# A change to a kernel

A Trainium2 kernel in raw Bass. Each change is traced through the code before it is run; then its result is given, and at the end why.

## The inputs

From the reference program:

~~~python
D_MODEL = 1024
BATCH = 1
SEQ = 256
DEPTH = 2
CHUNK = 64
N_A_LAYERS = DEPTH // 2
N_B_LAYERS = DEPTH - N_A_LAYERS
MIX_WIDTH = D_MODEL
MEM_TOKENS = 256
MEM_HEADS = 4
MEM_WIDTH = D_MODEL // 4
MEM_HEAD_DIM = MEM_WIDTH // MEM_HEADS
A_WIDTH = MIX_WIDTH - MEM_WIDTH
A_HEADS = 4
A_HEAD_DIM = A_WIDTH // A_HEADS
A_CONV = 4
B_HEAD_DIM = 64
B_HEADS = A_WIDTH // B_HEAD_DIM
B_WIDTH = B_HEADS * B_HEAD_DIM
BAND_CHUNKS = 9
BAND = BAND_CHUNKS * CHUNK
KV_PAD = BAND - CHUNK
MAX_REL = 128
REL_SIZE = MAX_REL + CHUNK
D_FF = ((8 * D_MODEL // 3 + 127) // 128) * 128
FFN_CONV = 3
A_IN = 4 * A_WIDTH + 2 * A_HEADS + MEM_WIDTH
B_IN = B_WIDTH + MEM_WIDTH
EPS = 1e-6
GRID_W = 64
CTX_LEN = 256
NA_HEADS = 8
NA_HEAD_DIM = 64
NA_WIDTH = NA_HEADS * NA_HEAD_DIM
NA_KH = 8
NA_KW = 16
HG_HEADS = 4
HG_KEY_DIM = 128
HG_VAL_DIM = 128
HG_KEY = HG_HEADS * HG_KEY_DIM
HG_VAL = HG_HEADS * HG_VAL_DIM
HG_CHUNK = 32
D_FF_2 = 2816
CONV_W = 3
N_EVEN = (DEPTH + 1) // 2
N_ODD = DEPTH // 2
def setup_inputs(seed=0):
    out = dict(first_inputs(seed))
    for name, value in second_inputs(seed + 1).items():
        if name != "x":
            out[name + "_2"] = value
    return out
def setup_inputs(seed=0):
    import zlib
    import numpy as np
    out = dict(_drawn_inputs(seed))
    spreads = {}
    factors = {'a_conv_b': 6.293,
     'ffn_conv_b': 3.687,
     'norm_mix_w_2': 4.556,
     'norm_ffn_w_2': 5.873,
     'na_rpb_2': 8.0,
     'hg_lb_logits_2': 8.0,
     'hg_norm_w_2': 8.0,
     'od_conv_b_2': 64.0,
     'ffn_conv_b_2': 8.0,
     'final_norm_w_2': 8.228}
    for name, (base, spread) in spreads.items():
        noise = np.random.default_rng([zlib.crc32(name.encode()), seed]).standard_normal(out[name].shape)
        drawn = base * np.exp(spread * noise) if base else spread * noise
        out[name] = __import__('jax').numpy.asarray(drawn.astype(out[name].dtype))
    for name, factor in factors.items():
        out[name] = (out[name] * factor).astype(out[name].dtype)
    return out
~~~

## The kernel

This version passes the check below. Parts that the changes do not touch are left out, as marked.

~~~python
import concourse.bass as bass
from concourse import mybir
from contextlib import ExitStack
FP = mybir.dt.float32
FR = mybir.dt.float32r
U32 = mybir.dt.uint32
ACT = mybir.ActivationFunctionType
ALU = mybir.AluOpType
AXX = mybir.AxisListType.X
P = 128
D = 1024
KB = D // P
T = 256
# ... lines 14 to 17 left out
NEG = -1e30
MH, MD = 4, 192
BH = 12
HGH = 4
# ... lines 22 to 28 stand in the diff
    for n, name in enumerate(order):
        if name == "ada":
            out.append((f"{prefix}{order[:n].count(name)}", 1, "ada", None))
# ... lines 32 to 38 stand in the diff
STREAM = [
    ("mk0", 1, "fm", "ctx"), ("mv0", 1, "tm", "ctx"),
    ("a_qm", 1, "fm", "lat"), *beside(A_BESIDE, None), ("a_qk", 4, "fm", "lat"), ("a_o", 3, "fm", "lat"),
    ("ada_a", 8, "ada", None), ("mk1", 1, "fm", "ctx"), ("mv1", 1, "tm", "ctx"), ("a_out", 4, "fm", "mix"), ("ffn0", 3 * NI, "ffn", "lat"),
    ("kv_k0", 1, "fm", "lat"), ("b_qm", 1, "fm", "lat2"), *beside(B_BESIDE, "ada_b"),
    ("b_out2", 2, "fm", "mix"), ("ffn1", 3 * NI, "ffn", "lat"),
    ("e_ff0", 1, "fm2", "both"), ("e_fb0", 1, "fm2", "both"), ("e_hq0", 1, "fm", "lat"), ("e_hi0", 1, "tm2", "both"),
    ("e_ff1", 1, "fm2", "both"), ("ada_h0", 3, "ada", None),
    ("e_hg0", 1, "fm", "lat"), ("e_hq1", 1, "fm", "lat"), ("ada_h1", 3, "ada", None),
    ("e_fb1", 1, "fm2", "both"), ("ada_h2", 3, "ada", None),
# ... lines 49 to 55 stand in the diff
class Job:
    def __init__(self, unit, kind, half, src, number, banked):
        self.unit, self.kind, self.half, self.src = unit, kind, half, src
        self.number, self.banked = number, banked
def plan():
    jobs, unit, number, banked, last, ada, seen, split = {}, 0, 0, 0, [], {}, 0, [0]
    for name, units, kind, src in STREAM:
        out = []
        if kind == "ada":
            ada[name] = seen
            seen += units
        for u in range(units):
            for half in range(2 if kind.endswith("2") else 1):
                fills = kind != "ada" and not (kind == "ffn" and ffn_kind(u) == "down")
                out.append(Job(unit + u, kind, half, src, number, banked if fills else None))
                number += kind != "ada"
                banked += fills
            last.append(number)
            split.append(split[-1] + (kind != "ada"))
        jobs[name] = out
        unit += units
    return jobs, unit, last, ada, split
# ... lines 78 to 81 left out
JOBS, NU, LAST, ADA, SPLIT = plan()
JOBS["b_out"] = JOBS["b_out0"] + JOBS["b_out1"] + JOBS["b_out2"]
B_BEGUN = {n: (6, 7, 0, 1, 2, 3, 4) for n in range(2)}
MODS = [(n, j) for n in ADA for j in JOBS[n]]
# ... lines 86 to 91 left out
H_ADA = ADA["ada_h0"]
def pieces_beside(order, prefix):
    out = {}
    for n, name in enumerate(order):
# ... lines 96 to 107 stand in the diff
               ("fin_w2", 8), ("a_conv", 60), ("a_head", 6), ("ffn_conv", 4 * NI * 8), ("od_conv", 32),
               ("ada_b", 96), ("hg_lb", 16), ("hg_w", 4), ("cc", 16), ("gate_b", 8)]:
    VECS[_n] = (_at, _w)
# ... lines 111 to 119 left out
def build(nc, io, out):
    JN = JOBS
    with ExitStack() as ctx:
# ... lines 123 to 210 left out
        hg = area(7168, HGH, T)
# ... lines 212 to 240 left out
        L = [psum("L0"), psum("L1")]
        Dn = [psum(f"D{i}") for i in range(4)]
        M0 = psum("M0")
        N0 = psum("N0")
        ident = cn("ident")
        m_rows = M0[:, T:512]
        ada_row = sb("ada_row", [P, T])
        m_cols = M0[:, 0:192].rearrange("p (a b) -> p a b", b=2)
        def tile(h, qb, q, k, w, v, mix, bufs, bias=None, needs=None):
            pr = (h % 2) * 64
            return dict(w=w, pr=pr, qb=qb, mix=mix + h // 2, bias=bias, v=v, p=bufs[0], needs=needs,
# ... lines 252 to 261 left out
        T_A = memory_tiles(0, qm, (a_p, a_t), "a_qm")
        T_B = memory_tiles(1, bqm, (b_p, b_t), "b_qm") + \
            [tile(h, qb, bq, lambda p, c, w: bk[p, c, 0:w], P * (qb + 1),
                  [bv[:, kb, h * 64:h * 64 + 64] for kb in range(qb + 1)], 0, (b_p, b_t),
                  band[:, h, P * qb:P * qb + P * (qb + 1)].unsqueeze(1), f"b_q{h // 4}")
             for h, qb in paired(BH)]
        T_N = [tile(h, qb, nq, lambda p, c, w: nk[c][p, 0:w], 512,
                    [nv[:, kb, h * 64:h * 64 + 64] for kb in range(4)], 0, (n_p, n_t),
# ... lines 270 to 276 stand in the diff
        unit_hi = sem("unit_hi")
        job_done, job_evac = sem("job_done"), sem("job_evac")
        out_done = sem("out_done")
        dve_step, act_step = sem("dve_step"), sem("act_step")
        R = {n: sem(n) for n in (
            "ones_set", "sc_clear", "cc_ready", "rows_clear", "ada_out", "ada_turned", "ctx_hi", "ctx_lo", "sq_done", "ss_done", "rv_done", "rs_done", "t_done",
            "h_hi_done", "h_lo_done", "rs_turn", "ctx_t", "sg_done", "v1_done", "rs1_done", "x_ready", "mod_ready", "q_silu", "o_sig",
# ... lines 284 to 289 left out
        MIX = {"memA": 2, "ml": 4, "memB": 6, "B": 12, "hg": 16, "na": 20, "od": 24}
# ... lines 291 to 305 left out
        def _(sp):
            for v in range(RING):
                sp.dma_start(raw[v][:], io["units"][v]).then_inc(raw_full[v], 16)
            whole = NU // RING
            with sp.Fori(1, whole) as g:
                for r in range(RING):
                    sp.wait_ge(raw_used[r], g)
                    sp.dma_start(raw[r][:], io["units"][bass.ds(RING * g + r, 1)].rearrange("a p n -> (a p) n")) \
                        .then_inc(raw_full[r], 16)
            for v in range(whole * RING, NU):
                sp.wait_ge(*used(v - RING))
                sp.dma_start(raw[v % RING][:], io["units"][v]).then_inc(raw_full[v % RING], 16)
# ... lines 318 to 322 left out
        def _(gp):
# ... lines 324 to 335 left out
            gp.wait_ge(R["at_o"], len(T_A) + 8)
# ... lines 337 to 339 left out
            gp.wait_ge(R["mix_lo_done"], MIX["hg"])
            gp.dma_start(nbias, io["nax"]).then_inc(ld["nbias"], 16)
        @block.scalar
        def _(act):
# ... lines 344 to 350 left out
            def rows_out():
                name, j = MODS[copied[0]]
                if copied[0] % 4 == 3:
# ... lines 354 to 356 left out
                    A.activation(ada_row[:], m_rows, ACT.Copy).then_inc(R["ada_out"], 1)
# ... lines 358 to 401 left out
            def attention(tl, t0, g0, banks, beside={}, after={}, extra={}):
                pairs = len(tl) // 2
                SB_, PT_, OB = banks
                for s in range(pairs + 3):
                    if s < pairs:
                        for i in (2 * s, 2 * s + 1):
                            a, g = tl[i], t0 + i
                            act.wait_ge(R["at_max"], g + 1)
                            if g >= 4:
                                act.wait_ge(R["at_tp"], g - 3)
                            A.activation(a["p"][g % 4][:, 0:a["w"]], SB_[g % len(SB_)][:, 0:a["w"]], ACT.Exp,
                                         bias=small[g % 4][:, 0:1], scale=1.0 if a["bias"] is None else -1.0,
                                         accum_out=small[g % 4][:, 1:2]) \
                                .then_inc(R["at_exp"], 1)
                    for i in (2 * s, 2 * s + 1):
                        kind, j = beside.get(i, (None, None))
                        if kind == "ada":
                            rows_out()
                        elif kind == "part":
                            upto(j[3])
                        elif kind == 0:
                            upto(j.unit + 2)
                        if i in extra:
                            extra[i]()
                        kind, j = beside.get(i - 2, (None, None))
                        if kind == 1 and j in after:
                            act.wait_ge(job_evac, j.banked + 1)
                            after[j]()
                    if 0 <= s - 2 < pairs and s % 2:
                        gg = (s - 2) // 2
                        act.wait_ge(R["at_o"], t0 + 4 * gg + 4)
                        A.activation(mix_hi[:, tl[4 * gg]["mix"], :], OB[(g0 + gg) % 2], ACT.Copy) \
                            .then_inc(R["mix_hi_done"], 1)
                    if 0 <= s - 1 < pairs:
                        a, g = tl[2 * s - 2], t0 + 2 * s - 2
                        w = a["w"]
                        if g >= 2:
                            act.wait_ge(R["at_o"], g)
                        if w <= T:
                            act.wait_ge(R["at_tp"], g + 2)
                            A.activation(a["t"][:, :, 0:w], Dn[2][:].rearrange("p (a b) -> p a b", b=T)[:, :, 0:w], ACT.Copy) \
                                .then_inc(R["at_pt"], 2)
                        else:
                            for c in range(2):
                                act.wait_ge(R["at_tp"], g + c + 1)
                                A.activation(a["t"][c], PT_[c], ACT.Copy).then_inc(R["at_pt"], 1)
# ... lines 448 to 491 left out
            A.activation(h_hi[:, :, T:512], t[:], ACT.Copy).then_inc(R["ctx_hi"], 1)
# ... lines 493 to 511 left out
            attention(T_A, 0, 0, NARROW, BESIDE_A, {JOBS[f"a_qk{n}"][0]: (lambda n=n: q_silu(n, None)) for n in range(2)})
# ... lines 513 to 525 left out
            for h in range(MH + 1):
# ... lines 527 to 534 left out
                if h:
# ... lines 536 to 539 left out
                    A.activation(m_sq[:, 0, :], Dn[2][:, 0:T], ACT.Square).then_inc(R["ml_sq"], 1)
                    A.activation(m_sq[pr:pr + 64, 1, :], Dn[2][pr:pr + 64, T:512], ACT.Square) \
# ... lines 542 to 579 left out
            A.activation(lb[:, 0:2], lb[:, 0:2], ACT.Exp).then_inc(R["lb_exp"], 1)
            def ctx_hi(k):
                act.wait_ge(R["mod_ready"], 1)
# ... lines 583 to 589 stand in the diff
                square(x, n)
                rows_hi(lambda k: vc("ffn_g", KB + k), n)
            jobs("b_out", b_rows)
# ... lines 593 to 613 left out
            for e in range(2 * HGH + 2):
# ... lines 615 to 618 left out
                if 0 < e <= 2 * HGH:
# ... lines 620 to 622 left out
                    A.activation(s_kt.rearrange("p a b -> p (a b)"), Dn[1][:], ACT.Copy).then_inc(R["hg_kdt"], 1)
# ... lines 624 to 636 left out
                if e == 2 * HGH:
                    upto(JOBS["e_nq"][0].unit + 1)
# ... lines 639 to 644 left out
                if e == 3:
                    of("e_hg0")
                    silu(hg[:, 0:2, :])
# ... lines 648 to 653 left out
                if e == 6:
                    of("e_hg1")
                    silu(hg[:, 2:4, :])
                if e >= 2 and e % 2 == 0:
                    h = e // 2 - 1
                    act.wait_ge(R["hg_o"], e)
                    A.activation(hf[1][:, h, 0:T], N0[:, 0:T], ACT.Copy).then_inc(R["hg_sq"], 1)
                    A.activation(hf[0][:, h, 0:T], N0[:, 0:T], ACT.Square).then_inc(R["hg_sq"], 1)
# ... lines 662 to 664 left out
                    A.activation(rs[:], var[:], ACT.Sqrt).then_inc(R["hg_rs"], 1)
                    act.wait_ge(R["hg_h"], h + 1)
                    A.activation(mix_hi[:, 4 + h, :], hf[0][:, h, T:512], ACT.Copy).then_inc(R["mix_hi_done"], 1)
# ... lines 668 to 674 stand in the diff
            apply(lambda k: mod[:, 0, 24 + k, 0:1])
            ffn("ffn2", 2, ACT.Gelu)
            stat(x, ffn_parts(2))
            act.wait_ge(R["mod_ready"], 3)
# ... lines 679 to 695 left out
        def _(dve):
# ... lines 697 to 712 left out
            def bank(j):
                return L[j.banked % 2]
# ... lines 715 to 723 left out
            def stat(dim=D):
                dve.wait_ge(R["ss_done"], stats[0] + 1)
                stats[0] += 1
                step(V.tensor_scalar(var[:], N0[:, 0:T], 1.0 / dim, EPS, ALU.mult, ALU.add))
# ... lines 728 to 773 left out
            def attention(tl, t0, g0, mixbase, banks, beside={}, evac=None, after={}):
                pairs = len(tl) // 2
                SB_, PT_, OB = banks
                for s in range(pairs + 2):
                    fillers = [(i, *beside.get(i, (None, None))) for i in (2 * s, 2 * s + 1)]
                    if s < pairs:
                        for i in (2 * s, 2 * s + 1):
                            a, g = tl[i], t0 + i
                            dve.wait_ge(R["at_sc"], g + 1)
                            b = SB_[g % len(SB_)][:, 0:a["w"]]
                            if a["bias"] is None:
                                V.tensor_reduce(small[g % 4][:, 0:1], b, AXX, ALU.max, negate=True) \
                                    .then_inc(R["at_max"], 1)
                            else:
                                b = b.rearrange("p (a b) -> p a b", b=a["bias"].shape[-1])
                                V.tensor_tensor_reduce(b, b, a["bias"], -1.0, 3e38, ALU.add, ALU.min,
                                                       small[g % 4][:, 0:1]).then_inc(R["at_max"], 1)
                        for i in (2 * s, 2 * s + 1):
                            a, g = tl[i], t0 + i
                            dve.wait_ge(R["at_exp"], g + 1)
                            step(V.reciprocal(small[g % 4][:, 2:3], small[g % 4][:, 1:2]))
                            sync()
                            p = a["p"][g % 4][:, 0:a["w"]]
                            V.tensor_scalar(p, p, small[g % 4][:, 2:3], None, ALU.mult).then_inc(R["at_nrm"], 1)
                    for i, kind, j in fillers:
                        if kind == "part":
                            upto(j[3])
                        elif kind == 0:
                            upto(j.unit + 2)
                    for i, kind, j in fillers:
                        if kind == 1:
                            dve.wait_ge(job_done, j.number + 1)
                            evac[j](bank(j)).then_inc(job_evac, 1)
                        if i in after:
                            after[i]()
                    if 0 <= s - 2 < pairs and s % 2:
                        gg = (s - 2) // 2
                        m = tl[4 * gg]["mix"]
                        dve.wait_ge(R["mix_hi_done"], mixbase + gg + 1)
                        V.tensor_tensor(mix_lo[:, m, :], OB[(g0 + gg) % 2], mix_hi[:, m, :].bitcast(FP),
                                        ALU.subtract).then_inc(R["mix_lo_done"], 1)
# ... lines 815 to 829 left out
            def ffn(name, f, offsets, gate=None, scaled=True, g=None):
# ... lines 831 to 893 left out
                for n in range(4):
# ... lines 895 to 898 left out
                    if gate is None:
                        dst = x[:, 2 * n:2 * n + 2, :]
                        part = f_y if n % 2 else f_g
                        step(V.tensor_tensor(part, pair(Dn[n][:]), over_rows(rs[:]), ALU.mult))
                        sync()
                        V.tensor_tensor(dst, dst, part, ALU.add).then_inc(R["x_ready"], 1)
# ... lines 905 to 921 left out
            dve.wait_ge(R["ctx_hi"], 1)
# ... lines 923 to 964 left out
            def gate_columns():
# ... lines 966 to 972 left out
                V.memset(m_rows, 0.0).then_inc(R["rows_clear"], 1)
# ... lines 974 to 977 left out
            attention(T_A, 0, 0, 0, NARROW, BESIDE_A, stores, {2: gate_bias})
# ... lines 979 to 987 left out
            def weight_logs(h):
                dve.wait_ge(R["ml_s"], h + 1)
                step(V.tensor_copy(m_em[h % 2], Dn[1][:, T:512]))
                step(V.tensor_scalar(m_arg[:, 0:T], Dn[1][:, 0:T], g_col[:, 0, h:h + 1], 0.0, ALU.add, ALU.min))
                V.tensor_scalar(m_arg[:, T:T + P], Dn[1][:, P:T], g_col[:, 1, h:h + 1], 0.0, ALU.add, ALU.min) \
                    .then_inc(R["ml_arg"], 1)
            def weigh(h):
                dve.wait_ge(R["ml_mask"], 2 * h + 2)
                V.scalar_tensor_tensor(m_p, Dn[0][:, 0:384], MD ** -0.5, m_e, ALU.mult, ALU.mult) \
                    .then_inc(R["ml_p"], 1)
            def numerator(h):
# ... lines 999 to 1003 left out
                step(V.scalar_tensor_tensor(m_d, Dn[3][:, 0:T], -1.0, m_em[h % 2], ALU.mult, ALU.max))
                sync()
                step(V.scalar_tensor_tensor(m_d, Dn[3][:, 0:T], 1.0, m_d, ALU.mult, ALU.max))
# ... lines 1007 to 1009 left out
                step(V.scalar_tensor_tensor(ao[:, full, :], Dn[2][:, 0:T], vc("a_head", full), ao[:, full, :],
                                            ALU.mult, ALU.mult))
                step(V.scalar_tensor_tensor(ao[hp, half, :], Dn[2][hp, T:512], vc("a_head", half)[hp],
                                            ao[hp, half, :], ALU.mult, ALU.mult))
            def variance(h):
                dve.wait_ge(R["ml_ss"], h + 1)
                sync()
                V.scalar_tensor_tensor(m_v[:, h, :], N0[:, 0:T], 1.0 / MD, m_d2, ALU.mult, ALU.add) \
# ... lines 1018 to 1042 left out
            for i in range(2):
                b3 = slice(3 * i, 3 * i + 3)
                dve.wait_ge(R["ml_h"], 4 * i + 4)
                dve.wait_ge(R["mix_hi_done"], MIX["memA"] + i + 1)
                V.tensor_tensor(mix_lo[:, b3, :], m_hm[:, b3, :], mix_hi[:, b3, :].bitcast(FP), ALU.subtract) \
                    .then_inc(R["mix_lo_done"], 1)
            def modulation(layer, c0, c1, ready, gains, fin=None):
                dve.wait_ge(R["ada_turned"], 6 * layer + c1 // 8)
                bias = vc("ada_b", 48 * layer + c0, c1 - c0).unsqueeze(2).to_broadcast([P, c1 - c0, 2])
                step(V.tensor_tensor(mod[:, layer, c0:c1, :], m_cols[:, 48 * layer + c0:48 * layer + c1, :], bias, ALU.add))
                sync()
                for slot, blk, c, name, at in gains:
                    step(V.scalar_tensor_tensor(gain[:, slot, :], mod[:, layer, blk:blk + KB, c], 1.0,
                                                vc(name, at, KB), ALU.add, ALU.mult))
                sync()
                if fin is not None:
                    step(V.tensor_tensor(gain[:, fin, :], gain[:, fin, :], vc("fin_g", 0, KB), ALU.mult))
                    sync()
                V.tensor_copy(mod_mark[:], ones[:, 0:1]).then_inc(R["mod_ready"], 1)
                dve.wait_ge(R["mod_ready"], ready)
            jobs("mk1", to_mkv(1, 0))
            stat()
            modulation(0, 0, 16, 1, [(0, 8, 1, "mix_w2", 0), (1, 8, 0, "mix_w2", 0)], fin=1)
# ... lines 1066 to 1086 left out
            step(V.tensor_copy(rs_col[:], Dn[2][:, 0:2]))
# ... lines 1088 to 1099 left out
            def ctx_rows(k):
                if k >= 2:
                    c = k - 2
                    dve.wait_ge(R["h_hi_done"], rounded[0] + c + 1)
                    V.scalar_tensor_tensor(h_lo[:, c, T:512], ctx_t[c % 2], mod[:, 0, c, 1:2],
                                           h_hi[:, c, T:512].bitcast(FP), ALU.add, ALU.subtract).then_inc(R["h_lo_done"], 1)
                    dve.wait_ge(R["h_lo_done"], rounded[0] + c + 1)
                if k < KB:
                    dve.wait_ge(ld["ctx"], 32)
                    dve.wait_ge(R["rs_done"], 2)
                    V.scalar_tensor_tensor(ctx_t[k % 2], ctxx[:, k, :], gain[:, 0, k:k + 1], rs2, ALU.mult, ALU.mult) \
# ... lines 1111 to 1117 stand in the diff
            residual("b_out", g=lambda k: vc("ffn_g", KB + k))
            ffn("ffn1", 1, CAUSAL3, scaled=False)
            dve.wait_ge(R["lb_exp"], 1)
            step(V.tensor_tensor(lb[:, 3], lb[:, 0], lb[:, 1], ALU.add))
            sync()
            step(V.reciprocal(lb[:, 3], lb[:, 3]))
            sync()
# ... lines 1125 to 1131 stand in the diff
            sync()
            step(V.scalar_tensor_tensor(var[:], N0[:, T:512], 1.0 / D, v1, ALU.mult, ALU.add))
            sync()
# ... lines 1135 to 1164 left out
            def mask(e):
# ... lines 1166 to 1168 left out
                V.copy_predicated(s_am[e % 2], chunk_mask[e % 2].bitcast(U32), Dn[0][:, 0:T]) \
                    .then_inc(R["hg_am"], 1)
            def decays(e):
                d = e % 2
                dve.wait_ge(R["hg_g"], e + 1)
                order = (lambda ap: ap[:, ::-1]) if d else (lambda ap: ap)
                V.tensor_tensor_scan(order(s_b[d]), order(resets[d]), order(s_b[d]), 0.0, ALU.mult, ALU.add) \
# ... lines 1176 to 1179 left out
                end = c3[:, :, 0:1] if d else c3[:, :, CH - 1:CH]
                cend = s_b[d][:, T:T + 1] if d else s_b[d][:, 511:512]
                step(V.tensor_tensor(s_bd[d][:, 0:T].rearrange("p (c n) -> p c n", n=CH),
                                     end.to_broadcast([P, NCH, CH]), c3, ALU.subtract))
                V.tensor_tensor(s_bd[d][:, T:512], cend.to_broadcast([P, T]), s_b[d][:, T:512], ALU.subtract) \
                    .then_inc(R["hg_bd"], 1)
            def states(e):
# ... lines 1187 to 1190 left out
                step(V.tensor_copy(s_st[:, chunks[0], :], Dn[1][:, 0:P]))
                sync()
                for a, b in zip(chunks[:-1], chunks[1:]):
                    ins = V.scalar_tensor_tensor(s_st[:, b, :], s_st[:, a, :], s_dec[e % 2][:, a:a + 1],
                                                 Dn[2 + a // 4][:, (a % 4) * P:(a % 4) * P + P], ALU.mult, ALU.add)
# ... lines 1196 to 1209 left out
            for n in range(2):
# ... lines 1211 to 1213 left out
                homes[JOBS[f"e_hg{n}"][0]] = hg[:, 2 * n:2 * n + 2, :]
# ... lines 1215 to 1226 left out
            for i in range(1, passes + 3):
                if i < passes:
                    forget(i)
                if i >= 4 and i % 2 == 0:
# ... lines 1231 to 1236 left out
                    V.tensor_tensor(hf[0][:, h, T:512], hf[1][:, h, 0:T], hg[:, h, :], ALU.mult) \
# ... lines 1238 to 1244 left out
                if i >= 4 and i % 2 == 0:
                    dve.wait_ge(R["mix_hi_done"], MIX["B"] + h + 1)
                    V.tensor_tensor(mix_lo[:, 4 + h, :], hf[0][:, h, T:512], mix_hi[:, 4 + h, :].bitcast(FP),
                                    ALU.subtract).then_inc(R["mix_lo_done"], 1)
                if i >= 3 and i % 2:
                    h = (i - 3) // 2
                    dve.wait_ge(R["hg_ss"], h + 1)
                    step(V.tensor_scalar(var[:], N0[:, T:512], 1.0 / P, EPS, ALU.mult, ALU.add))
# ... lines 1253 to 1259 left out
                    upto(H_BESIDE[i][-1].unit)
                if i == passes:
                    upto(JOBS["e_nq"][1].unit)
# ... lines 1263 to 1275 stand in the diff
            apply(lambda k: gain[:, 2, k:k + 1], shift=lambda k: mod[:, 0, 24 + k, 0:1])
            ffn("ffn2", 2, CENTRED3, lambda k: mod[:, 0, 40 + k, 0:1])
            stat()
# ... lines 1279 to 1284 left out
            def short_conv(n):
                dve.wait_ge(job_evac, JOBS["o_cu"][2 * n + 1].banked + 1)
                at = VECS["od_conv"][0] + 8 * n
                if n:
                    dve.wait_ge(R["mix_lo_done"], MIX["na"] + n)
# ... lines 1290 to 1293 left out
            def short_lo(n):
                dve.wait_ge(R["mix_hi_done"], MIX["na"] + n + 1)
                V.tensor_tensor(mix_lo[:, 2 * n:2 * n + 2, :], ocv, mix_hi[:, 2 * n:2 * n + 2, :].bitcast(FP),
                                ALU.subtract).then_inc(R["mix_lo_done"], 1)
            for n, j in enumerate(JOBS["o_cu"]):
# ... lines 1299 to 1304 left out
                elif n:
# ... lines 1306 to 1314 left out
        def _(pe):
# ... lines 1316 to 1321 left out
            def job(j, first=False, h_base=None, mixed=None, parts=(0, 1), order=range(KB), mid=None, begin=True, end=True):
                s = j.unit % RING
                w = [r[s][:].rearrange("p (k n) -> p k n", n=256) for r in (whi, wlo)]
                rows = (mix_hi, mix_lo) if j.src == "mix" else (h_hi, h_lo)
                c0, cw = {"lat": (0, T), "lat2": (T, T), "mix": (0, T), "ctx": (T, T), "both": (0, 512)}[j.src]
                if 0 in parts and begin:
                    pe.wait_ge(*used(j.unit))
                    if j.banked >= 2:
                        pe.wait_ge(job_evac, j.banked - 1)
                b = L[j.banked % 2]
                halves = (0,) if j.kind == "fm2" else parts
                def product(part, k, start, stop):
                    if j.kind in ("fm", "ffn"):
                        dst = b[:, part * T:part * T + T]
                        W = [q[:, k, part * P:part * P + P] for q in w]
                        H = [q[:, k, c0:c0 + cw] for q in rows]
                    elif j.kind == "fm2":
                        dst = b[:]
                        W = [q[:, k, j.half * P:j.half * P + P] for q in w]
                        H = [q[:, k, :] for q in rows]
                    else:
                        dst = b[:, part * 256:part * 256 + 256]
                        at = (c0 if j.kind == "tm" else j.half * T) + part * P
                        W = [q[:, k, at:at + P] for q in rows]
                        H = [q[:, k, :] for q in w]
                    return mm3(dst, W, H, start, stop)
                if first:
                    for n, k in enumerate(order):
                        if h_base is not None:
                            pe.wait_ge(R["h_lo_done"], h_base + k + 1)
                        if mixed is not None:
                            pe.wait_ge(R["mix_lo_done"], mixed(k))
                        for part in halves:
                            ins = product(part, k, begin and n == 0 and part == 0, end and n == len(order) - 1)
                        if mid and n == 5:
                            mid()
                else:
                    for part in halves:
                        for k in range(KB):
                            ins = product(part, k, k == 0, k == KB - 1)
                if 1 in parts and end:
                    ins.then_inc(job_done, 1)
            def jobs(name, fresh=False, after={}, mixed=None, order=range(KB), mid=None, begun={}):
                for n, j in enumerate(JOBS[name]):
                    rest = [k for k in order if k not in begun.get(n, ())]
                    job(j, n in begun or n == 0 and (fresh or mixed is not None), h_in[0] if fresh else None, mixed,
                        order=rest, mid=mid, begin=n not in begun)
# ... lines 1369 to 1372 left out
            def turn(n):
                pe.wait_ge(R["ada_out"], n + 1)
                for c in range(2):
                    ins = mm(m_cols[:, 8 * n + c:8 * n + 8:2, :], ada_row[:, c * P:c * P + P], cn("fold"), start=True, stop=True)
                ins.then_inc(R["ada_turned"], 1)
            def modulate(n, first=False):
                v, u = MODS[n][1].unit, n % 4
                if u == 0 and not first:
                    turn(n // 4 - 1)
                pe.wait_ge(raw_full[v % RING], 16 * (v // RING + 1))
                for i in range(2):
                    for g in range(4):
                        k = 2 * g + i
                        ins = mm(m_rows[32 * g:32 * g + 8, :], sc[:, k, 6 - 2 * u:14 - 2 * u],
                                 raw[v % RING][:, k * 256:k * 256 + 256], start=i == 0 and u == 0, stop=i == 1 and u == 3)
                ins.then_inc(raw_used[v % RING], 1)
            def sums(i):
                pe.wait_ge(R["sq_done"], 4 * stats[0] + i + 1)
                for k in (2 * i, 2 * i + 1):
                    ins = mm(N0[:, 0:T], ones[:, 0:P], sq[:, k, :], start=k == 0, stop=k == KB - 1)
# ... lines 1393 to 1401 left out
            def residual(name, mixed, order=range(KB), late=False, begun={}):
                if name == "e_out":
                    pe.wait_ge(R["mix_lo_done"], MIX["na"])
                jobs(name, after={1: lambda: sums(0), 2: lambda: sums(1)}, mixed=mixed, order=order, begun=begun)
                if not late:
                    last_sums()
            def attention(tl, t0, g0, mixbase, banks, beside={}, after={}, mixed=None):
                pairs = len(tl) // 2
                SB_, PT_, OB = banks
                for s in range(pairs + 2):
# ... lines 1412 to 1417 left out
                                pe.wait_ge(job_evac, stored(a["needs"]))
                            mm(SB_[g % len(SB_)][:, 0:a["w"]], a["q"], a["k"], start=True, stop=True) \
                                .then_inc(R["at_sc"], 1)
# ... lines 1421 to 1427 stand in the diff
                            job(j, parts=(kind,))
                        if i in after:
                            after[i]()
# ... lines 1431 to 1454 left out
            def boundary_sums(i):
                pe.wait_ge(R["sq_done"], 4 * stats[0] + i + 1)
                for k in (2 * i, 2 * i + 1):
                    mm(N0[:, 0:T], ones[:, 0:P], sq[:, k, :], start=k == 0, stop=k == KB - 1, skip_group_check=True)
                pe.wait_ge(R["sg_done"], 2 * i + 2)
                for k in (2 * i, 2 * i + 1):
                    ins = mm(N0[:, T:512], ones[:, 0:P], sg[:, k, :], start=False, stop=k == KB - 1, skip_group_check=True)
# ... lines 1462 to 1464 left out
            def ffn(name, f, mid=None, behind=sums):
                jl = JOBS[name]
                j0, u0, b0 = jl[0].number, jl[0].unit, jl[0].banked
                def chunk(r, i, which):
# ... lines 1469 to 1471 left out
                    b = L[(b0 + which) % 2]
                    w = [q[s][:].rearrange("p (k n) -> p k n", n=256) for q in (whi, wlo)]
                    for part in range(2):
                        for k in range(KB):
                            ins = mm3(b[:, part * T:part * T + T], [q[:, k, part * P:part * P + P] for q in w],
                                      [q[:, k, 0:T] for q in (h_hi, h_lo)], k == 0, k == KB - 1)
                    ins.then_inc(job_done, 1)
                def down(r, i, first=False):
# ... lines 1480 to 1483 left out
                    for kt in range(2):
                        for c in range(KB):
                            ins = mm3(Dn[c // 2][:, (c % 2) * T:(c % 2) * T + T],
# ... lines 1487 to 1490 left out
                def last_down():
# ... lines 1492 to 1495 left out
                    for c in range(KB):
                        for kt in range(2):
                            ins = mm3(Dn[c // 2][:, (c % 2) * T:(c % 2) * T + T],
# ... lines 1499 to 1505 left out
                job(jl[0], True, h_in[0], mid=mid)
                h_in[0] += KB
                for j in jl[1:4]:
                    job(j)
# ... lines 1510 to 1543 left out
            attention(T_A, 0, 0, 0, NARROW, BESIDE_A, {4: gate_transposes})
# ... lines 1545 to 1550 left out
            job(JOBS["a_o"][0])
            def scores(h):
# ... lines 1553 to 1555 left out
                mm(Dn[1][:, 0:T], sel, g_row[0:4, 4, :], start=True, stop=True)
                mm(Dn[1][:, T:512], sel, g_row[0:4, 5, :], start=True, stop=True)
                for sb_, (c, w) in enumerate(((0, T), (T, P))):
                    q0 = T - w
                    mm(Dn[0][:, c:c + w], ak[:, full, sb_ * P:sb_ * P + P], aq[:, full, q0:T],
                       start=True, stop=False)
                    ins = mm(Dn[0][:, c:c + w], ak[hp, half, sb_ * P:sb_ * P + P], aq[hp, half, q0:T],
# ... lines 1563 to 1571 left out
            pe.wait_ge(R["mix_lo_done"], MIX["memA"])
            scores(0)
            job(JOBS["a_o"][1])
            for h in range(MH):
# ... lines 1576 to 1582 left out
                weighted(Dn[2][:, 0:T], lambda s: av[:, s, full * P:full * P + P])
                weighted(Dn[2][hp, T:512], lambda s: av[:, s, half * P + pr:half * P + pr + 64])
                weighted(Dn[3][:, 0:T], lambda s: ones[:, 0:P]).then_inc(R["ml_num"], 1)
                if h < 2:
                    job(JOBS["a_o"][2], parts=(h,))
                pe.wait_ge(R["ml_sq"], 2 * h + 2)
                mm(N0[:, 0:T], ones[:, 0:P], m_sq[:, 0, :], start=True, stop=False)
                mm(N0[:, 0:T], ones[hp, 0:P], m_sq[hp, 1, :], start=False, stop=True).then_inc(R["ml_ss"], 1)
                modulate(2 * h, h == 0)
                modulate(2 * h + 1)
            turn(1)
# ... lines 1594 to 1597 left out
            residual("a_out", lambda k: MIX["memA"] + (k // 3 + 1 if k < 6 else 0), [6, 7, 0, 1, 2, 3, 4, 5], late=True)
# ... lines 1599 to 1602 left out
            for tb in range(2):
                ins = mm(Dn[2][:, tb:tb + 1], rs[0:1, tb * P:tb * P + P], ones[0:1, 0:1], start=True, stop=True)
            ins.then_inc(R["rs_turn"], 1)
# ... lines 1606 to 1618 stand in the diff
            jobs("e_hi0")
            def head_sums(h):
                pe.wait_ge(R["hg_sq"], 2 * h + 2)
                mm(N0[:, T:512], ones[:, 0:P], hf[0][:, h, 0:T], start=True, stop=True).then_inc(R["hg_ss"], 1)
            for e in range(2 * HGH):
                h, d = e // 2, e % 2
                pe.wait_ge(R["hg_kd"], e + 1)
                for tb in range(2):
                    mm(Dn[0][:, tb * P:tb * P + P], s_k[d][:, tb * P:tb * P + P], s_q[d][:, tb * P:tb * P + P],
                       start=True, stop=True)
                for b in range(4):
                    ins = nc.tensor.transpose(Dn[1][:, b * P:b * P + P], s_bd[d][:, b * P:b * P + P], ident)
                ins.then_inc(R["hg_att"], 1)
                modulate(H_ADA + 3 * e, e == 0)
                job(H_BESIDE[e][0])
# ... lines 1634 to 1640 left out
                for tb in range(2):
                    mm(Dn[1][:, 0:P], s_kt[:, 2 + tb, :], hv[:, 2 + tb, h * P:h * P + P], start=tb == 0,
                       stop=tb == 1)
                for tb in range(2):
                    ins = mm(Dn[2 + tb][:], s_kt[:, tb, :], s_vb[:, tb, :], start=True, stop=True)
                ins.then_inc(R["hg_u"], 1)
                modulate(H_ADA + 3 * e + 1)
                if len(H_BESIDE[e]) == 2:
                    job(H_BESIDE[e][1])
# ... lines 1650 to 1653 left out
                for tb in range(2):
                    mm(N0[:, tb * P:tb * P + P], hv[:, tb, h * P:h * P + P], s_am[d][:, tb * P:tb * P + P],
                       start=d == 0 and tb == 0, stop=False, skip_group_check=True)
                for c in range(NCH):
                    ins = mm(N0[:, c * CH:c * CH + CH], s_st[:, c, :], s_q[d][:, c * CH:c * CH + CH],
                             start=False, stop=d == 1 and c == NCH - 1, skip_group_check=True)
                ins.then_inc(R["hg_o"], 1)
                modulate(H_ADA + 3 * e + 2)
            job(JOBS["e_nq"][0])
# ... lines 1663 to 1672 stand in the diff
            jobs("o_cu")
            residual("o_out", lambda k: MIX["na"] + k // 2 + 1)
            ffn("ffn3", 3)
def kernel(**inputs):
    import numpy as np
    import concourse.bacc as bacc
    from concourse.bass_utils import run_bass_kernel_spmd as run
    a = {k: np.asarray(v) for k, v in inputs.items()}
    def rows(m):
        return np.ascontiguousarray(m.T.reshape(KB, P, -1).transpose(1, 0, 2))
    def cols(v):
        v = v.reshape(v.shape[:-1] + (-1, P))
        return np.moveaxis(v, -1, 0)
    def units(w):
        n = w.shape[1] // 256
        return w.reshape(KB, P, n, 256).transpose(2, 1, 0, 3).reshape(n, P, 2048)
    def ffn_units(first, second, down):
        g, u = units(first), units(second)
        d = down.reshape(NI, 2, P, D).transpose(0, 2, 1, 3).reshape(NI, P, 2048)
# ... lines 1692 to 1694 left out
        return np.stack(out + [d[NI - 1]])
    wa, e, o = a["a_w_in"][0], a["ev_w_in_2"][0], a["od_w_in_2"][0]
    ev = [units(e[:, 512 * i:512 * i + 512]) for i in range(8)]
    oc, ou = units(o[:, D:2 * D]), units(o[:, 2 * D:])
    mem_kv = [units(a["mem_w_kv"][l]) for l in range(2)]
# ... lines 1700 to 1711 stand in the diff
        units(wa[:, 3080:]), units(wa[:, 1536:2304]), units(wa[:, :1536]), units(wa[:, 2304:3072]), ada[0][:8], mem_kv[1],
        units(a["a_w_out"][0]),
# ... lines 1714 to 1722 stand in the diff
    ]
    def taps(w, b, order):
        return np.concatenate([cols(w[list(order)]).transpose(0, 2, 1), cols(b)[:, :, None]], axis=2)
# ... lines 1726 to 1728 left out
    parts = {
        "mix_g": cols(a["norm_mix_g"]), "ffn_g": cols(a["norm_ffn_g"]), "kv_g": cols(a["kv_norm_g"]),
        "fin_g": cols(a["final_g"]), "mix_w2": cols(a["norm_mix_w_2"]), "ffn_w2": cols(a["norm_ffn_w_2"]),
# ... lines 1732 to 1734 left out
        "ffn_conv": np.stack(ffn_taps, 1),
        "od_conv": taps(a["od_conv_w_2"][0], a["od_conv_b_2"][0], CENTRED),
        "ada_b": cols(a["ada_b_2"]), "hg_lb": cols(a["hg_lb_logits_2"]), "hg_w": cols(a["hg_norm_w_2"][0]),
        "cc": cols(np.stack([a["c_2"][0], a["c_ctx_2"]])).transpose(0, 2, 1),
        "gate_b": np.broadcast_to(a["a_gate_b"][0], (P, 8)),
    }
    vecs = np.concatenate([parts[n].reshape(P, -1) for n in VECS], axis=1)
    i = np.arange(P)
    q, k = i[:, None], i[None, :]
    same = (q // CH) == (k // CH)
    f32 = np.float32
    scan_f, scan_b = np.ones((P, 512), f32), np.ones((P, 512), f32)
# ... lines 1747 to 1751 left out
    start = np.clip(c - 8, 0, 48)[:, None]
    cc = np.arange(64)[None, :]
    consts = {
        "ident": np.eye(P, dtype=f32), "causal": (q <= k).astype(f32),
        "m_f": np.tile((same & (q <= k)).astype(f32), (1, 2)), "m_b": np.tile((same & (q >= k)).astype(f32), (1, 2)),
        "scan_f": scan_f, "scan_b": scan_b, "row4": (i[:, None] // CH == np.arange(4)[None]).astype(f32),
        "fold": (i[:, None] % 32 == np.arange(8)[None]).astype(f32),
    }
    cons = np.concatenate([consts[n] for n in CONS], axis=1)
    hcons = np.concatenate([consts[n] for n in HCONS], axis=1)
    relx = np.pad(a["b_rel_bias"][0][:, ::-1], ((0, 0), (127, 193)), mode="edge")
    band = np.concatenate([relx[:, P * (1 - b) + 127 - i[:, None] + np.arange(P * (b + 1))[None]] for b in range(2)],
                          axis=2).transpose(1, 0, 2)
    late = (np.arange(384) // 64 == 1) | (np.arange(384) // 64 == 5)
    band = np.where((i[:, None] < 64)[:, :, None] & late[None, None], f32(NEG), band)
    rpb = np.pad(a["na_rpb_2"][0][:, 4:11, :], ((0, 0), (0, 0), (48, 48)))
    row, col = (1 - i // 64)[:, None, None] + np.arange(6)[None, :, None], (63 - c[:, None, None]) + cc[None]
    inside = ((cc >= start) & (cc < start + 16))[:, None, None, :]
    nax = np.where(inside, rpb[:, row, col].transpose(1, 0, 2, 3), f32(NEG)).reshape(P, 48, 64)
    arrays = {
        "x": rows(a["x"][0]), "mem": rows(a["mem"][0]), "ctx": rows(a["ctx_2"][0]),
        "vecs": vecs, "cons": cons, "gate": wa[:, 3072:3080].reshape(KB, P, 8).transpose(1, 0, 2),
        "units": np.concatenate(stream), "hcons": hcons, "band": band, "nax": nax,
# ... lines 1775 to 1777 left out
    for n in arrays:
        arrays[n] = np.ascontiguousarray(arrays[n])
# ... lines 1780 to 1784 left out
    return got.transpose(2, 1, 0).reshape(1, T, D)
~~~

## The check

Each version is built for the chip and then run in the instruction-level simulator with its race detector on. The run must end, and the outputs must be finite and agree with the reference within bounds. A version can fail by a data race, a semaphore race, a deadlock, NaN or inf, wrong values, a read of memory that it has not written, or a refusal by the build. The simulator fills memory that was never written with NaN and refuses most reads of bytes that still belong to an earlier tile.

## Change 1, to the kernel above

~~~diff
--- before.py
+++ after.py
@@ -22,7 +22,8 @@
 CH = 32
 NCH = T // CH
 B_BESIDE = """kv_v0 kv_v0 b_q0 b_q0 ada kv_k1 kv_k1 ada kv_v1 kv_v1 ada b_q1 b_q1 ada kv_k2 kv_k2 ada kv_v2 kv_v2 ada
-              b_q2 b_q2 ada b_out0 ada ada b_out1 ada ada b_out0 ada ada ada ada ada""".split()
+              b_q2 b_q2 ada ada b_out0 b_out1 b_out0 - b_out1 - b_out0 b_out1""".split()
+OUT_PARTS = ((6, 7, 0), (1, 2), (3,))
 A_BESIDE = "a_v0 a_v0 a_v1 a_v1 a_v2 a_v2 a_qk0 a_qk0 a_qk1 a_qk1".split()
 def beside(order, prefix):
     out = []
@@ -32,7 +33,7 @@
         elif name in ("b_out0", "b_out1"):
             if name == "b_out0" and name not in order[:n]:
                 out += [("b_out0", 1, "fm", "mix"), ("b_out1", 1, "fm", "mix")]
-        elif name not in order[:n]:
+        elif name != "-" and name not in order[:n]:
             kind = "tm" if name[:-1] in ("kv_v", "a_v") else "fm"
             out.append((name, 1, kind, "lat2" if name.startswith("b_q") else "lat"))
     return out
@@ -49,7 +50,7 @@
     ("e_hi1", 1, "tm2", "both"), ("ada_h3", 3, "ada", None),
     ("e_hg1", 1, "fm", "lat"), ("e_nk0", 1, "fm2", "both"), ("ada_h4", 6, "ada", None),
     ("e_nk1", 1, "fm2", "both"), ("ada_h5", 6, "ada", None),
-    ("e_nq", 2, "fm", "lat"), ("e_nv", 2, "tm2", "both"),
+    ("e_nq", 2, "fm", "lat"), ("e_nv", 2, "tm2", "both"), *[(f"ada_n{n}", 1, "ada", None) for n in range(8)],
     ("e_out", 4, "fm", "mix"), ("ffn2", 3 * NI, "ffn", "lat"),
     ("o_b", 4, "fm", "lat"), ("o_cu", 8, "fm", "lat"), ("o_out", 4, "fm", "mix"), ("ffn3", 3 * NI, "ffn", "lat"),
 ]
@@ -96,12 +97,13 @@
         if name == "ada":
             out[n] = ("ada", f"{prefix}{order[:n].count(name)}")
         elif name in ("b_out0", "b_out1"):
-            j, again = JOBS[name][0], name in order[:n]
-            out[n] = ("part", (j, (1, 2) if again else (6, 7, 0), not again, j.unit + 2))
-        else:
+            j, again = JOBS[name][0], order[:n].count(name)
+            out[n] = ("part", (j, OUT_PARTS[again], not again, JOBS["b_out0"][0].unit + 2))
+        elif name != "-":
             out[n] = (order[:n].count(name), JOBS[name][0])
     return out
 BESIDE_A, BESIDE_B = pieces_beside(A_BESIDE, None), pieces_beside(B_BESIDE, "ada_b")
+BESIDE_N = {2 * n + 1: ("ada", f"ada_n{n}") for n in range(8)}
 VECS = {}
 _at = 0
 for _n, _w in [("mix_g", 16), ("ffn_g", 16), ("kv_g", 8), ("fin_g", 8), ("mix_w2", 16), ("ffn_w2", 16),
@@ -270,7 +272,7 @@
                     rpb_and_zeros(h * 6 + 2 - 2 * qb))
                for h, qb in paired(8)]
         NARROW = ([Dn[0], Dn[1]], [Dn[2][:, 0:T], Dn[2][:, T:512]], [N0[:, 0:T], Dn[3][:, 0:T]])
-        WIDE = ([Dn[0], Dn[1], L[0], L[1]], [Dn[2][:], Dn[3][:]], [N0[:, 0:T], m_rows])
+        WIDE = ([Dn[0], Dn[1], L[0], L[1]], [Dn[2][:], Dn[3][:]], [N0[:, 0:T], N0[:, T:512]])
         ld = {n: sem(f"ld_{n}") for n in ("x", "mem", "vec", "con", "gate", "ctx", "band", "nbias", "hcons")}
         raw_full = [sem(f"raw_full{i}") for i in range(RING)]
         raw_used = [sem(f"raw_used{i}") for i in range(RING)]
@@ -583,7 +585,7 @@
                 act.wait_ge(R["ctx_t"], k + 1)
                 A.activation(h_hi[:, k, T:512], ctx_t[k % 2], ACT.Identity, bias=mod[:, 0, k, 1:2]) \
                     .then_inc(R["h_hi_done"], 1)
-            attention(T_B, len(T_A), 2, NARROW, BESIDE_B, extra={25 + k: (lambda k=k: ctx_hi(k)) for k in range(KB)})
+            attention(T_B, len(T_A), 2, NARROW, BESIDE_B, extra={23 + k: (lambda k=k: ctx_hi(k)) for k in range(KB)})
             upto(JOBS["b_out"][2].unit)
             def b_rows(n, j):
                 upto(JOBS["b_out"][3].unit)
@@ -668,7 +670,7 @@
             rows_out()
             jobs("e_nq")
             jobs("e_nv")
-            attention(T_N, len(T_A) + len(T_B), 10, WIDE)
+            attention(T_N, len(T_A) + len(T_B), 10, WIDE, BESIDE_N)
             jobs("e_out", lambda n, j: square(x, n))
             root()
             act.wait_ge(R["mod_ready"], 2)
@@ -1111,7 +1113,7 @@
                         .then_inc(R["ctx_t"], 1)
                 if k == KB + 1:
                     rounded[0] += KB
-            between = {24 + k: (lambda k=k: ctx_rows(k)) for k in range(KB + 2)}
+            between = {22 + k: (lambda k=k: ctx_rows(k)) for k in range(KB + 2)}
             between[5] = lambda: dve.wait_ge(ld["band"], 16)
             attention(T_B, len(T_A), 2, MIX["ml"], NARROW, BESIDE_B, stores, between)
             upto(JOBS["b_out"][2].unit)
@@ -1125,7 +1127,6 @@
             step(V.tensor_tensor(lb[:, 2], lb[:, 0], lb[:, 3], ALU.mult))
             sync()
             step(V.tensor_scalar(lb[:, 3], lb[:, 2], -1.0, 1.0, ALU.mult, ALU.add))
-            modulation(0, 16, 48, 2, [(2, 32, 0, "ffn_w2", 0)])
             dve.wait_ge(R["ss_done"], stats[0] + 1)
             stats[0] += 1
             step(V.tensor_scalar(v1, N0[:, 0:T], EPS / D, EPS * EPS, ALU.mult, ALU.add))
@@ -1263,13 +1264,14 @@
                 if i % 2 == 0 and i < passes:
                     values(i // 2)
             upto(JOBS["e_nq"][0].unit + 1)
+            modulation(0, 16, 48, 2, [(2, 32, 0, "ffn_w2", 0)])
             jobs("e_nq", lambda n, j, b: V.tensor_scalar(nq[:, 2 * n:2 * n + 2, :], pair(b[:]), 0.125, None, ALU.mult))
             jobs("e_nv", lambda n, j, b: V.tensor_copy(nv[:, 2 * (n % 2):2 * (n % 2) + 2, 256 * (n // 2):256 * (n // 2) + 256],
                                                        pair(b[:])))
             step(V.memset(n_zero, 0.0))
             sync()
             dve.wait_ge(ld["nbias"], 16)
-            attention(T_N, len(T_A) + len(T_B), 10, MIX["hg"], WIDE)
+            attention(T_N, len(T_A) + len(T_B), 10, MIX["hg"], WIDE, BESIDE_N)
             modulation(1, 0, 48, 3, [(3, 8, 0, "mix_w2", KB), (4, 32, 0, "ffn_w2", KB)])
             residual("e_out", lambda k: mod[:, 0, 16 + k, 0:1])
             stat()
@@ -1421,7 +1423,7 @@
                     for i in (2 * s, 2 * s + 1):
                         kind, j = beside.get(i, (None, None))
                         if kind == "ada":
-                            modulate(ADA[j], j.endswith("_b0"))
+                            modulate(ADA[j], j == "ada_b0")
                         elif kind == "part":
                             job(j[0], True, None, mixed, order=j[1], begin=j[2], end=False)
                         elif kind is not None:
@@ -1606,13 +1608,12 @@
             def b_mixed(k):
                 return MIX["memB"] + k + 1 if k < 6 else MIX["ml"] + k - 5
             attention(T_B, len(T_A), 2, MIX["ml"], NARROW, BESIDE_B, mixed=b_mixed)
-            turn(5)
+            turn(3)
             h_in[0] += KB
-            job(JOBS["b_out0"][0], True, None, b_mixed, order=(3, 4), begin=False, end=False)
-            job(JOBS["b_out1"][0], True, None, b_mixed, order=(1, 2, 3, 4), begin=False, end=False)
+            job(JOBS["b_out0"][0], True, None, b_mixed, order=(4,), begin=False, end=False)
+            job(JOBS["b_out1"][0], True, None, b_mixed, order=(4,), begin=False, end=False)
             residual("b_out", b_mixed, [6, 7, 0, 1, 2, 3, 4, 5], late=True, begun=B_BEGUN)
             ffn("ffn1", 1, last_sums, behind=boundary_sums)
-            pe.wait_ge(R["mod_ready"], 2)
             jobs("e_ff0", fresh=True)
             jobs("e_fb0")
             jobs("e_hq0")
@@ -1663,10 +1664,10 @@
             head_sums(HGH - 1)
             job(JOBS["e_nq"][1])
             jobs("e_nv")
-            turn(11)
             pe.wait_ge(R["mix_lo_done"], MIX["hg"])
             pe.wait_ge(job_evac, evacuated("e_out"))
-            attention(T_N, len(T_A) + len(T_B), 10, MIX["hg"], WIDE)
+            attention(T_N, len(T_A) + len(T_B), 10, MIX["hg"], WIDE, BESIDE_N)
+            turn(11)
             residual("e_out", lambda k: MIX["hg"] + (k + 1 if k < 4 else 0), [4, 5, 6, 7, 0, 1, 2, 3])
             ffn("ffn2", 2)
             jobs("o_b", fresh=True)
@@ -1700,12 +1701,14 @@
     ada = [units(a["ada_w_2"][l]) for l in range(2)]
     kv, bw = units(a["w_kv"]), units(a["b_w_in"][0])
     side = [n if n != "ada" else f"ada{B_BESIDE[:i].count(n)}" for i, n in enumerate(B_BESIDE)]
-    by_name = {f"ada{n}": ada[0][8 + n] for n in range(16)}
+    by_name = {f"ada{n}": ada[0][8 + n] for n in range(8)}
+    by_name["-"] = None
+    ada_h = np.concatenate([ada[0][16:], ada[1][:16]])
     for n in range(3):
         by_name.update({f"kv_k{n}": kv[n], f"kv_v{n}": kv[3 + n], f"b_q{n}": bw[n]})
     bo = units(a["b_w_out"][0])
     by_name.update(b_out0=np.stack([bo[0], bo[1]]))
-    beside_b = [by_name[n].reshape(-1, P, 2048) for n in dict.fromkeys(side) if n != "b_out1"]
+    beside_b = [by_name[n].reshape(-1, P, 2048) for n in dict.fromkeys(side) if n not in ("b_out1", "-")]
     up, up2 = a["ffn_w_up"], a["ffn_w_up_2"]
     stream = [
         mem_kv[0],
@@ -1714,9 +1717,9 @@
         ffn_units(up[0][:, FF:], up[0][:, :FF], a["ffn_w_down"][0]),
         kv[:1], bw[3:4], *beside_b, bo[2:],
         ffn_units(up[1][:, FF:], up[1][:, :FF], a["ffn_w_down"][1]),
-        ev[4][:1], ev[5][:1], ev[3][:1], ev[6][:1], ev[4][1:], ada[1][:3], ev[7][:1], ev[3][1:], ada[1][3:6],
-        ev[5][1:], ada[1][6:9], ev[6][1:], ada[1][9:12], ev[7][1:], ev[1][:1], ada[1][12:18], ev[1][1:], ada[1][18:],
-        ev[0], ev[2], units(a["ev_w_out_2"][0]),
+        ev[4][:1], ev[5][:1], ev[3][:1], ev[6][:1], ev[4][1:], ada_h[:3], ev[7][:1], ev[3][1:], ada_h[3:6],
+        ev[5][1:], ada_h[6:9], ev[6][1:], ada_h[9:12], ev[7][1:], ev[1][:1], ada_h[12:18], ev[1][1:], ada_h[18:],
+        ev[0], ev[2], ada[1][16:], units(a["ev_w_out_2"][0]),
         ffn_units(up2[0][:, :FF], up2[0][:, FF:], a["ffn_w_down_2"][0]),
         units(o[:, :D]), np.stack([oc, ou], 1).reshape(8, P, 2048), units(a["od_w_out_2"][0]),
         ffn_units(up2[1][:, :FF], up2[1][:, FF:], a["ffn_w_down_2"][1]),
~~~

### Trace

**Step 1, the hunks in order.**
- `B_BESIDE`: 16 ada items become 8; "-" items are added; `b_out0`/`b_out1` come in three parts by `OUT_PARTS`.
- `beside`: skips "-".
- `STREAM`: `ada_n0..7` come between `e_nv` and `e_out`.
- `pieces_beside`: part by count, `upto` bound `b_out0.unit + 2`; `BESIDE_N` at i = 1, 3, ..., 15.
- `WIDE`: second output buffer moves from `m_rows` (bank M0) to `N0[:, T:512]`.
- ACT and DVE context rows move two indices earlier.
- DVE `modulation(0, 16, 48, 2, ...)` moves behind the hg loop; PE's `wait_ge(R["mod_ready"], 2)` goes.
- `attention(T_N ...)` gets `BESIDE_N` on three engines.
- PE: first-flag is `j == "ada_b0"`, `turn(5)` becomes `turn(3)`, `turn(11)` goes behind the attention, leftover `b_out` parts are (4,).
- Host: units reordered.

**Step 2, unit order against host data.** ADA: `ada_a` 0, `ada_b0..7` 8..15, `ada_h0..5` 16..39 (3+3+3+3+6+6 = 24), `ada_n0..7` 40..47; total 48 as before. Host: `ada[0][:8]`, `ada[0][8+n]` for n < 8, `ada_h` = 8 + 16 = 24 units cut at 3, 6, 9, 12, 18, then `ada[1][16:]` (8) between `ev[2]` and `ev_w_out_2`. The order agrees. `dict.fromkeys(side)` meets b_q2, ada6, ada7, b_out0; `by_name["b_out0"]` stacks both units, and "-" and `b_out1` are filtered, so `None` is never reshaped.

**Step 3, turns.** `modulate(n)` with n % 4 == 0 calls `turn(n // 4 - 1)` unless first.
- n=8: first. n=12: `turn(2)`. Then the explicit `turn(3)`.
- n=16: first by `e == 0`. n=20..36: `turn(4)`..`turn(8)`.
- n=40: `j == "ada_b0"` is false, so `turn(9)`. n=44: `turn(10)`. Then `turn(11)`.

Every turn occurs once. The old `endswith("_b0")` would also have given False for `ada_n0`. `turn(9)` waits for `ada_out` 10: `rows_out()` for n=39 stands before ACT's `jobs("e_nq")`. `turn(11)` needs 12, given by ACT at i=15. T_N has 8 × 2 = 16 tiles, so s=7 covers i=15 on each engine.

**Step 4, the b_out parts.** Indices: b_q2 at 20, 21; ada at 22, 23; b_out0 at 24, 26, 30; b_out1 at 25, 28, 31. Each gets (6,7,0), (1,2), (3), then (4,), and `B_BEGUN` leaves k=5. `begin` is True only for count 0. Could a `mixed` wait block for ever? k=3 needs `mix_lo_done` 6+3+1 = 10, which is group 5 over base 4, emitted by DVE at s = 13. PE asks at i=30, s=15, after its s=13 outputs. For k=0 the value 7 comes at DVE s=7, asked at s=12; for k=2 the value 9 comes at s=11, asked at s=13. No cycle. Both units are converted by `upto(b_out0.unit + 2)`, each before its own job. They sit in different L banks, as their banked numbers are consecutive.

**Step 5, context rows earlier.** `ctx_hi(0)` now runs at i=23 and writes `h_hi[:, 0, T:512]`, which b_q2 ("lat2") reads at i=20, 21. Does the write overtake that read? DVE evacuates b_q2 at i=21 after `dve.wait_ge(job_done, j.number + 1)`, and issues `ctx_rows(0)` only at i=22. ACT waits `ctx_t` ≥ 1 before writing. That wait closes it. DVE at k=2 (i=24) needs ACT's `ctx_hi(0)` at i=23; k=3 (i=25) needs ACT's i=24, placed after ACT's s=12 exps, which need maxima that DVE has already issued and PE's `at_tp`, and for which DVE itself waits (`at_exp`) before its fillers. k=9 lands at i=31, inside s ≤ 17.

**Step 6, the moved modulation.** It waits `ada_turned` ≥ 0 + 48/8 = 6, so `turn(5)`, done at n=24 inside the hg loop. Does an earlier reader want its result? In printed code, `mod[:, 0, 16..47]` and `gain[:, 2]` are read by the e_out residual and by ffn2, both later; ACT waits `mod_ready` 2 after e_out. The removed PE wait therefore leaves no printed reader unguarded.

M0 also holds `m_rows`. DVE has passed `hg_ss` ≥ 4, issued by PE after modulate(39), so those PE writes are complete. `turn(9)` sits behind `job_evac, evacuated("e_out")`, which DVE can satisfy only with the e_nv evacuations that follow the modulation. ACT's copy of `m_rows` for n=39 may overlap DVE's read of `m_cols`: disjoint bytes in one bank, two reads. No printed wait orders them. The Trainium skill's PSUM page says even reads of one bank × quadrant by two engines collide, so this stays open as a bank exposure.

**Step 7, raw ring in T_N.** e_out units now come after the eight ada units. The raw slots are freed by PE's `modulate` in attention, and e_out is printed only afterwards, in `jobs("e_out")` on ACT and in `residual("e_out")` on DVE. Lookahead inside `jobs` is left out; the `upto(j.unit + 2)` form printed elsewhere would reach only ada_n0 and ada_n1, which have no split (`kind != "ada"`). No hang shows.

**Step 8, `m_rows` use.** `modulate` writes 8 rows per quadrant and ACT copies all 128, relying on `V.memset(m_rows, 0.0)`. Under old `WIDE` attention output would have overwritten those zeros while the ada work ran; the new `WIDE` keeps M0 away from outputs. The `sc` and "fold" placements are left out, so whether either shares an area with T_N's buffers cannot be read.

**Step 9, both outputs in N0.** Group 0 goes to `N0[:, 0:T]`, group 1 to `N0[:, T:512]` (g0 = 10). Bytes are disjoint. Start flags clear bits over the bank but not data; the skill's PSUM page says only bits go, and four tiles already share one bank per group. PE's per-tile lines are left out.

Can PE's group 1 meet a reader of group 0? ACT's `mix_hi` copy of group 0 stands at s=3 before its `at_pt` copies for tiles 4 and 5, which PE's group 1 products must have; ACT is FIFO, so that read precedes. DVE's `mix_lo` subtraction of group 0, also at s=3, waits only `mix_hi_done`; no printed line holds PE's tile 4 product behind it. At about 390 ns it runs alongside ACT's 512-wide transpose copy of about 570 ns, so it probably ends first, but that is timing, not a wait. The waits of PE's output are left out.

**Step 10, ends of N0.** `head_sums(3)` and its DVE read precede `mix_lo_done` MIX["hg"], which PE awaits before T_N. After it, `residual("e_out")` waits MIX["na"] = 20 = 16 + 4 groups, so both halves are read before `sums` restarts N0.

**Step 11, weighing.** Order, counts, host data and semaphore values all agree. Two same-bank exposures remain, neither with overlapping bytes: the N0 halves, and the M0 reads. If anything fails, a bank conflict in N0 comes first in likelihood. The riskiest byte-level access, the early `h_hi` context write, closes on `act.wait_ge(R["ctx_t"], k + 1)`. A pass is the expected outcome, with real doubt for B.

Verdict before the run: it passes the check (chance of passing: 64 in 100).

### Result

The version failed with a data race.

~~~text
PsumBankConflict: PSUM bank conflict (core 0): DVE READ(M0) and the earlier Activation READ(M0) both use PSUM bank 6, partitions 0-31, and nothing orders them: the earlier instruction is Activation instruction #445 and engine DVE is only synchronized with Activation instructions through #444.
Prior Instruction I-1025 : ACT Activation wait:S[ada_turned]>=9 out=[dt.float32@ada_row_set:[[256, 128], [1, 256]]] in=[dt.float32@M0_set+256:[[512, 128], [1, 256]], 0, 1, 0] func=ActivationFunctionType.Copy  update:S[ada_out]++1
Current Instruction I-3104 : DVE TensorTensor wait:S[ada_turned]>=6 out=[dt.float32@mod_set+32:[[192, 128], [1, 64]]] in=[dt.float32@M0_set+32:[[512, 128], [1, 64]], dt.float32@vec_set+554:[[678, 128], [1, 32], [0, 2]]] op=AluOpType.add  update:S[dve_step]++1
~~~

## Trying a fix

Step 6: Activation #445 (I-1025) copies `m_rows` for n=39, while I-3104 in the moved `modulation` waits only `ada_turned` 6. DVE needs `ada_out` 10. Step 9 is the same slip: PE's next output group in N0 needs the previous `mix_lo_done`; M0 is taken.

~~~diff
--- before.py
+++ after.py
@@ -1265,4 +1265,5 @@
                     values(i // 2)
             upto(JOBS["e_nq"][0].unit + 1)
+            dve.wait_ge(R["ada_out"], 10)
             modulation(0, 16, 48, 2, [(2, 32, 0, "ffn_w2", 0)])
             jobs("e_nq", lambda n, j, b: V.tensor_scalar(nq[:, 2 * n:2 * n + 2, :], pair(b[:]), 0.125, None, ALU.mult))
@@ -1667,5 +1668,6 @@
             pe.wait_ge(R["mix_lo_done"], MIX["hg"])
             pe.wait_ge(job_evac, evacuated("e_out"))
-            attention(T_N, len(T_A) + len(T_B), 10, MIX["hg"], WIDE, BESIDE_N)
+            attention(T_N, len(T_A) + len(T_B), 10, MIX["hg"], WIDE, BESIDE_N,
+                      {8 + 4 * n: (lambda n=n: pe.wait_ge(R["mix_lo_done"], MIX["hg"] + n + 1)) for n in range(3)})
             turn(11)
             residual("e_out", lambda k: MIX["hg"] + (k + 1 if k < 4 else 0), [4, 5, 6, 7, 0, 1, 2, 3])
~~~

`ada_out` 10 orders the n=39 copy before DVE's read, and ACT reaches it before `jobs("e_nq")`. On PE, waits at i=8, 12 and 16 ask for 17, 18 and 19, given at DVE s=3, 5 and 7. Products of pair s-2 likely follow the fillers at step s, so no cycle shows. Left-out placement of `sc` and of the output lines is the remaining risk. Chance of passing: 70 in 100.

The patched version passed the check.

The pass confirms the M0 order: DVE now waits for the tenth copy; the patched version was not run on a chip. It cures that fault. The N0 waits rest on left-out PE output lines, as the forecast's "likely" admits. The try's "Step 9 is the same slip" is not shown by the pass. The pass shows that the patched version has no unordered N0 pair that the check reports, not that these waits were needed; they may repeat an existing wait.

## Why change 1 failed

Rule: two engines on one PSUM bank and quadrant must be ordered, reads and disjoint columns included. The Trainium skill's PSUM page measured ScalarE-read with VectorE-read raising `PSUM_COLLISION`, mostly with wrong data, so a chip is harmed whenever such reads overlap. Before the change, the modulation came before `e_ff0`, and `pe.wait_ge(R["mod_ready"], 2)` held PE, so no later ada product or copy could start until DVE had finished.

The trace in hindsight. Step 6 found the pair and the rule, then left the matter "open". Step 11 discounted it as having no "overlapping bytes", ranked N0 above it and forecast a pass. Bytes are not the measure: the cited rule goes by bank and quadrant.

The printed counts were enough. 39 % 4 is 3, so that copy sets `ada_out` to 10, while DVE asks only for `ada_turned` ≥ 6, which follows copy 6. Step 6 judged the removed PE wait by the readers of the modulation's result and covered PE's own M0 writes by other waits. It did not see that the removed wait had also kept ACT's later copies behind DVE's read.

The N0 exposure of step 9 is not in the message.

To carry over. When a PSUM access moves past work of another engine in the same bank and quadrant, compare its semaphore counts with that engine's accesses there, reads included. A pair of accesses by two engines in one bank and quadrant that no chain of waits orders is a failure, even with disjoint bytes.
